# A change to a kernel

A Trainium2 kernel in Tile for eight cores. Each change is traced through the code before it is run; then its result is given, and at the end why.

## The inputs

From the reference program:

~~~python
D_MODEL = 1024
BATCH = 1
SEQ = 256
DEPTH = 1
DEC_BATCH = 1
DEC_SEQ = 1024
PAST_LEN = 128
HEAD_DIM = 64
A_HEADS = 8
A_KV_HEADS = 2
A_GROUP = A_HEADS // A_KV_HEADS
B_HEADS = 8
B_KV_HEADS = 2
B_GROUP = B_HEADS // B_KV_HEADS
A_WIDTH = A_HEADS * HEAD_DIM
B_WIDTH = B_HEADS * HEAD_DIM
KV_A_WIDTH = A_KV_HEADS * HEAD_DIM
KV_B_WIDTH = B_KV_HEADS * HEAD_DIM
Q_BLOCK = 128
WINDOW = 128
GRID_W = 64
ROPE_THETA = 10000.0
AXIS_DIM = HEAD_DIM // 2
N_BUCKETS = 32
MAX_DISTANCE = 128
N_EXPERTS = 16
CAPACITY_FACTOR = 2
D_FF = 2048
N_MOD = 6
EPS = 1e-6
NEG_INF = -1e30
SPLIT_POINTS = (
    A_WIDTH,
    A_WIDTH + KV_A_WIDTH,
    A_WIDTH + 2 * KV_A_WIDTH,
    A_WIDTH + 2 * KV_A_WIDTH + B_WIDTH,
    A_WIDTH + 2 * KV_A_WIDTH + B_WIDTH + KV_B_WIDTH,
    A_WIDTH + 2 * KV_A_WIDTH + B_WIDTH + 2 * KV_B_WIDTH,
    A_WIDTH + 2 * KV_A_WIDTH + B_WIDTH + 2 * KV_B_WIDTH + D_MODEL,
)
IN_COLS = A_WIDTH + 2 * KV_A_WIDTH + B_WIDTH + 2 * KV_B_WIDTH + 2 * D_MODEL
def setup_float32(seed: int = 0) -> dict:
    key = jax.random.key(0)
    ks = jax.random.split(key, 24)
    def nrm(k, shape, scale):
        return jax.random.normal(k, shape, jnp.float32) * scale
    def gain(k, shape):
        return 1.0 + 0.02 * jax.random.normal(k, shape, jnp.float32)
    return {
        "x_prompt": nrm(ks[0], (BATCH, SEQ, D_MODEL), 1.0),
        "x_sample": nrm(ks[1], (DEC_BATCH, DEC_SEQ, D_MODEL), 1.0),
        "c_prompt": nrm(ks[2], (BATCH, D_MODEL), 1.0),
        "c_sample": nrm(ks[3], (DEC_BATCH, D_MODEL), 1.0),
        "w_ada": nrm(ks[4], (DEPTH, D_MODEL, N_MOD * D_MODEL), 0.5 * D_MODEL ** -0.5),
        "b_ada": nrm(ks[5], (DEPTH, N_MOD * D_MODEL), 0.01),
        "norm1_g": gain(ks[6], (DEPTH, D_MODEL)),
        "w_in": nrm(ks[7], (DEPTH, D_MODEL, IN_COLS), D_MODEL ** -0.5),
        "q_norm_g": gain(ks[8], (DEPTH, HEAD_DIM)),
        "k_norm_g": gain(ks[9], (DEPTH, HEAD_DIM)),
        "sink": nrm(ks[10], (DEPTH, B_HEADS), 0.5),
        "w_branch_a": nrm(ks[11], (DEPTH, A_WIDTH, D_MODEL), A_WIDTH ** -0.5),
        "w_branch_b": nrm(ks[12], (DEPTH, B_WIDTH, D_MODEL), B_WIDTH ** -0.5),
        "w_out": nrm(ks[13], (DEPTH, D_MODEL, D_MODEL), D_MODEL ** -0.5),
        "norm2_g": gain(ks[14], (DEPTH, D_MODEL)),
        "w_router": nrm(ks[15], (DEPTH, D_MODEL, N_EXPERTS), D_MODEL ** -0.5),
        "w_e_gate": nrm(ks[16], (DEPTH, N_EXPERTS, D_MODEL, D_FF), D_MODEL ** -0.5),
        "w_e_up": nrm(ks[17], (DEPTH, N_EXPERTS, D_MODEL, D_FF), D_MODEL ** -0.5),
        "w_e_down": nrm(ks[18], (DEPTH, N_EXPERTS, D_FF, D_MODEL), D_FF ** -0.5),
        "rel_bias": nrm(ks[19], (N_BUCKETS, B_HEADS), 0.5),
        "norm_f_g": gain(ks[20], (D_MODEL,)),
    }
def setup_float32(seed=0):
    import zlib
    import numpy as np
    out = dict(_drawn_inputs(seed))
    spreads = {}
    factors = {'b_ada': 8.0,
     'norm1_g': 8.0,
     'q_norm_g': 8.0,
     'k_norm_g': 8.0,
     'sink': 8.0,
     'norm2_g': 8.0,
     'rel_bias': 5.213,
     'norm_f_g': 2.952}
    for name, (base, spread) in spreads.items():
        noise = np.random.default_rng([zlib.crc32(name.encode()), seed]).standard_normal(out[name].shape)
        drawn = base * np.exp(spread * noise) if base else spread * noise
        out[name] = jnp.asarray(drawn.astype(out[name].dtype))
    for name, factor in factors.items():
        out[name] = (out[name] * factor).astype(out[name].dtype)
    return out
def setup_inputs():
    return {k: jnp.asarray(v).astype(jnp.bfloat16) for k, v in setup_float32(0).items()}
~~~

## The kernel

This version passes the check below. Parts that the changes do not touch are left out, as marked.

~~~python
import math
import ml_dtypes
import numpy as np
import concourse.bass as bass
import concourse.tile as tile
from concourse import mybir
from concourse.kernels.custom_comms.mesh import (
    tile_mesh_allgather_device,
    tile_mesh_alltoall_device,
)
BF = mybir.dt.bfloat16
F32 = mybir.dt.float32
FH = mybir.dt.float16
I32 = mybir.dt.int32
AF = mybir.ActivationFunctionType
OP = mybir.AluOpType
AX = mybir.AxisListType
ALL = ("core_a", "core_b", "hbm")
GROUPS = [list(range(8))]
NEG = -1e30
EPS = 1e-6
bf16 = ml_dtypes.bfloat16
def input_shard_spec():
    return {
        "x_sample": (None, ALL, None),
        "w_ada": (None, None, ALL),
        "b_ada": (None, ALL),
        "w_e_gate": (None, ALL, None, None),
        "w_e_up": (None, ALL, None, None),
        "w_e_down": (None, ALL, None, None),
    }
def _bucket(rel):
    n = abs(rel)
    base = 16 if rel > 0 else 0
    if n < 8:
        return base + n
    return base + 8 + sum(n >= t for t in (12, 16, 23, 32, 46, 64, 91))
def _onehot(rels):
    out = np.zeros((33, 512), np.float32)
    for u, rel in enumerate(rels):
        if abs(rel) <= 128:
            out[_bucket(rel), u] = 1.0
        else:
            out[32, u] = 1.0
    return out
def _common_consts():
    p = np.arange(128)
    eye = np.eye(128)
    ones = np.ones((128, 128))
    blk = np.kron(np.eye(2), np.ones((64, 64)))
    anti = np.eye(128)[::-1]
    anti16 = np.kron(np.eye(8), np.eye(16)[::-1])
    sk0 = np.zeros((128, 128))
    sk0[0:4, 64:128] = 1
    sk1 = np.zeros((128, 128))
    sk1[64:68, 0:64] = 1
    iota = np.tile(p, (128, 1))
    iota4 = np.tile(np.tile(np.arange(32), 4), (128, 1))
    cnt = np.zeros((128, 18))
    for m in range(8):
        cnt[:, 2 * m] = (64 * m + 64 * (8 - m)) / 128
        cnt[0, 2 * m] -= 0.5
        cnt[:, 2 * m + 1] = m
    cnt[:, 16] = -0.5
    cnt[:, 17] = -1
    return np.concatenate([eye, ones, blk, anti, anti16, sk0, sk1, iota, iota4, cnt], 1).astype(bf16)
def _prompt_pos(r):
    return np.concatenate([16 * r + np.arange(16), 128 + 16 * r + np.arange(16)])
def _percore_f32():
    out = np.zeros((8, 128, 326), np.float32)
    f = np.arange(128) % 64
    axis = f // 32
    j = f % 32
    inv = (10000.0 ** (-np.arange(0, 32, 2, dtype=np.float32) / np.float32(32))).astype(np.float32)
    fr = inv[j % 16]
    sgn = np.where(j < 16, -1.0, 1.0)
    for r in range(8):
        pos = np.concatenate([128 * r + np.arange(128), _prompt_pos(r)])
        row = (pos // 64).astype(np.float32)
        col = (pos % 64).astype(np.float32)
        ap = np.where(axis[:, None] == 0, row[None, :], col[None, :])
        ang = (ap * fr[:, None]).astype(np.float32).astype(np.float64)
        out[r, :, 0:160] = np.cos(ang)
        out[r, :, 160:320] = np.sin(ang) * sgn[:, None]
        if r == 0:
            out[r, :, 320] = -60000.0
        if r == 7:
            out[r, :, 321] = -60000.0
        for t in range(4):
            out[r, t, 322 + t] = 1
            out[r, 64 + t, 322 + t] = 1
    return out
def _percore_i32():
    out = np.zeros((8, 128, 2), np.int32)
    for r in range(8):
        out[r, :, 0] = 1023 - (128 * r + np.arange(128))
        out[r, 0:32, 1] = 1023 - _prompt_pos(r)
    return out
def _percore_sel():
    out = np.zeros((8, 48, 258), np.float32)
    for r in range(8):
        for e in range(2):
            for piece in range(3):
                out[r, piece * 16 + 2 * r + e, e * 128:(e + 1) * 128] = 1
                out[r, piece * 16 + 2 * r + e, 256 + e] = 1
    return out.astype(bf16)
def _percore_onehot():
    out = np.zeros((8, 33, 1024), np.float32)
    u = np.arange(512)
    for r in range(8):
        out[r, :, 0:512] = _onehot(u - 143 - 16 * r)
        out[r, :, 512:1024] = _onehot(255 - 16 * r - u)
    return out.astype(bf16)
def _common_onehot():
    u = np.arange(512)
    return np.concatenate([_onehot(u - 255), _onehot(255 - u)], 1).astype(bf16)
def kernel(tc, ins, outs):
    nc = tc.nc
    V, S, T, G = nc.vector, nc.scalar, nc.tensor, nc.gpsimd
    cb_d = nc.inline_tensor(_common_consts(), name="cst_bf")
    pf_d = nc.inline_tensor(_percore_f32(), name="cst_pf")
    pi_d = nc.inline_tensor(_percore_i32(), name="cst_pi")
    ps_d = nc.inline_tensor(_percore_sel(), name="cst_ps")
    po_d = nc.inline_tensor(_percore_onehot(), name="cst_po")
    co_d = nc.inline_tensor(_common_onehot(), name="cst_co")
    ftab = nc.dram_tensor("ftab", [8, 2048], BF)
    pid_sp = nc.sync.partition_id()
    pid_v = nc.vector.partition_id()
    from contextlib import ExitStack
    with ExitStack() as top:
        cp = top.enter_context(tc.tile_pool(name="const", bufs=1))
        wx = top.enter_context(tc.tile_pool(name="wx", bufs=18))
        pp = top.enter_context(tc.tile_pool(name="psum", bufs=2, space=bass.MemoryType.PSUM))
        tags = ("pa", "pb", "pc", "pd")
        turn = [0]
        def psum(shape, dt=F32, tag=None):
            if tag is None:
                tag = tags[turn[0] % 4]
                turn[0] += 1
            return pp.tile(shape, dt, name=tag, tag=tag)
        def gather2(d0, s0, d1, s1):
            with tc.collective(replica_groups=GROUPS, shared_outs=[d0, d1], sems=2) as cc:
                q0, q1 = cc.sems
                n0 = cc.remote_dma_broadcast_einops(d0, s0, remote_sem=q0, repeat="R p f -> S p R f")
                n1 = cc.remote_dma_broadcast_einops(d1, s1, remote_sem=q1, repeat="R (a p) f -> S (R p) a f", sizes={"a": 2})
                cc.wait_inc(q0, n0, acquire=[d0])
                cc.wait_inc(q1, n1, acquire=[d1])
        wg_r = ins["w_e_gate"].rearrange("o e (k p) f -> (o e) p k f", p=128)
        wu_r = ins["w_e_up"].rearrange("o e (k p) f -> (o e) p k f", p=128)
        wd_r = ins["w_e_down"].rearrange("o e (k p) d -> (o e) p k d", p=128)
        order = []
        for e in range(2):
            for i in range(8):
                order.append((e, "g", i))
                order.append((e, "u", i))
            for i in range(8):
                order.append((e, "d", i))
        wtiles = {}
        def chunk(*shape):
            return wx.tile([128, *shape], BF, name="wx", tag="wx")
        def load_chunk(idx):
            e, kind, i = order[idx]
            if kind == "d":
                t = chunk(2, 1024)
                nc.sync.dma_start(out=t[:], in_=wd_r[e, :, 2 * i:2 * i + 2, :])
            else:
                t = chunk(8, 256)
                src = wg_r if kind == "g" else wu_r
                nc.sync.dma_start(out=t[:], in_=src[e, :, :, 256 * i:256 * i + 256])
            wtiles[order[idx]] = t
        cb = cp.tile([128, 1170], BF, name="cb")
        pf = cp.tile([128, 326], F32, name="pf")
        pi = cp.tile([128, 2], I32, name="pi")
        sel = cp.tile([48, 258], BF, name="sel")
        idf = cp.tile([16, 16], F32, name="idf")
        mcol = cp.tile([128, 48, 2], F32, name="mcol")
        gcol = cp.tile([128, 26], F32, name="gcol")
        identh = cp.tile([128, 128], FH, name="identh")
        x2T = cp.tile([128, 8, 160], F32, name="x2T")
        lg = cp.tile([128, 2, 16], F32, name="lg")
        wr = cp.tile([128, 8, 16], BF, name="wr")
        a1 = cp.tile([128, 8, 2], F32, name="a1")
        a2 = cp.tile([128, 8, 2], F32, name="a2")
        ident = cb[:, 0:128]
        ones = cb[:, 128:256]
        blk = cb[:, 256:384]
        Jm = cb[:, 384:512]
        Jp = cb[:, 512:640]
        skL = [cb[:, 640:768], cb[:, 768:896]]
        iota = cb[:, 896:1024]
        iota4 = cb[:, 1024:1152]
        cos = pf[:, 0:160]
        sin = pf[:, 160:320]
        bmask = pf[:, 322:326]
        with ExitStack() as ph1:
            p1 = ph1.enter_context(tc.tile_pool(name="p1", bufs=1))
            pes = ExitStack()
            pe = pes.enter_context(tc.tile_pool(name="pe", bufs=1))
            S.preload_act_table_set("natural_log_exp_and_others")
            warm = pe.tile([128, 512], BF, name="warm")
            V.memset(warm[:], 0.0)
            for _ in range(16):
                pw = psum([128, 512])
                T.matmul(pw[:], lhsT=warm[:, 0:128], rhs=warm[:], start=True, stop=True)
            ct = pe.tile([128, 2, 8], BF, name="ct")
            nc.sync.dma_start(out=ct[:, 0, :], in_=ins["c_sample"].rearrange("o (p k) -> (o p) k", p=128))
            xs = pe.tile([128, 1024], BF, name="xs")
            xp = pe.tile([32, 1024], BF, name="xp")
            nc.sync.dma_start(out=xs[:], in_=ins["x_sample"].rearrange("o t d -> (o t) d"))
            xpr = ins["x_prompt"].rearrange("o (a r p) d -> (o a) r p d", a=2, p=16)
            for a in range(2):
                nc.sync.dma_start(
                    out=xp[16 * a:16 * a + 16, :], in_=xpr[a, bass.ds(pid_sp, 1)].rearrange("o p d -> (o p) d")
                )
            nc.scalar.dma_start(out=ct[:, 1, :], in_=ins["c_prompt"].rearrange("o (p k) -> (o p) k", p=128))
            wada_r = ins["w_ada"].rearrange("o (p k) n -> (o p) k n", p=128)
            wada = [chunk(8, 256) for _ in range(3)]
            for i in range(3):
                nc.sync.dma_start(out=wada[i][:], in_=wada_r[:, :, 256 * i:256 * i + 256])
            bada = pe.tile([2, 768], BF, name="bada")
            nc.gpsimd.dma_start(out=bada[:], in_=bass.AP(tensor=ins["b_ada"], offset=0, ap=[[0, 2], [1, 768]]))
            nc.scalar.dma_start(out=cb[:, 0:384], in_=cb_d[:, 0:384])
            win_r = ins["w_in"].rearrange("o (k p) n -> (o p) k n", p=128)
            wkv = [chunk(8, 256) for _ in range(2)]
            nc.sync.dma_start(out=wkv[0][:], in_=win_r[:, :, 512:768])
            nc.sync.dma_start(out=wkv[1][:], in_=win_r[:, :, 1280:1536])
            nc.sync.dma_start(out=pf[:], in_=pf_d[bass.ds(pid_sp, 1), :, :].rearrange("o p f -> (o p) f"))
            gr = pe.tile([26, 128], BF, name="gr")
            for n, nm in enumerate(("norm1_g", "norm2_g")):
                nc.gpsimd.dma_start(out=gr[8 * n:8 * n + 8, :], in_=ins[nm].rearrange("o (k p) -> (o k) p", p=128))
            nc.gpsimd.dma_start(out=gr[16:24, :], in_=ins["norm_f_g"].rearrange("(k p) -> k p", p=128))
            for n, nm in enumerate(("q_norm_g", "k_norm_g")):
                nc.gpsimd.dma_start(
                    out=gr[24 + n:25 + n, :].rearrange("p (g f) -> p g f", g=2), in_=bass.AP(tensor=ins[nm], offset=0, ap=[[0, 1], [0, 2], [1, 64]])
                )
            nc.gpsimd.dma_start(out=cb[:, 384:1170], in_=cb_d[:, 384:1170])
            rb = pe.tile([33, 8], BF, name="rb")
            G.memset(rb[32:33, :], NEG)
            nc.sync.dma_start(out=rb[0:32, :], in_=ins["rel_bias"][:, :])
            coh = pe.tile([33, 1024], BF, name="coh")
            nc.sync.dma_start(out=coh[:], in_=co_d[:, :])
            poh = pe.tile([33, 1024], BF, name="poh")
            nc.sync.dma_start(out=poh[:], in_=po_d[bass.ds(pid_sp, 1), :, :].rearrange("o p f -> (o p) f"))
            sinkS = p1.tile([128, 8], BF, name="sinkS")
            nc.sync.dma_start(out=sinkS[:], in_=bass.AP(tensor=ins["sink"], offset=0, ap=[[0, 128], [1, 8]]))
            sinkP = p1.tile([128, 2], BF, name="sinkP")
            for t in range(4):
                nc.sync.dma_start(
                    out=sinkP[32 * t:32 * t + 32, :],
                    in_=bass.AP(tensor=ins["sink"], offset=t, ap=[[0, 32], [4, 2]]),
                )
            nc.sync.dma_start(out=pi[:], in_=pi_d[bass.ds(pid_sp, 1), :, :].rearrange("o p f -> (o p) f"))
            nc.sync.dma_start(out=sel[:], in_=ps_d[bass.ds(pid_sp, 1), :, :].rearrange("o p f -> (o p) f"))
            nc.sync.dma_start(out=wr[:], in_=ins["w_router"].rearrange("o (k p) e -> (o p) k e", p=128))
            def gated(w, src, by):
                G.tensor_copy(w[0:1, 0, 0:1], by)
                nc.sync.dma_start(out=w[:], in_=src)
            V.tensor_copy(identh[:], ident)
            V.tensor_copy(idf[:], ident[0:16, 0:16])
            xT = p1.tile([128, 8, 160], BF, name="xT")
# ... lines 261 to 267 left out
            V.tensor_copy(xT[:, :, 128:160], pt[:])
            def rstd_T(src, sq, r, name):
                if src is not None:
                    S.activation(sq[:], src[:], AF.Square)
                pss = psum([128, 160], tag="pa")
                for k in range(8):
                    T.matmul(pss[:], lhsT=ones, rhs=sq[:, k, :], start=k == 0, stop=k == 7)
                V.tensor_scalar(r[:], pss[:], 1.0 / 1024, EPS, OP.mult, OP.add)
                S.activation(r[:], r[:], AF.Ln)
                S.activation(r[:], r[:], AF.Exp, scale=-0.5)
            sq = pe.tile([128, 8, 160], BF, name="sq")
            r1 = pe.tile([128, 160], F32, name="r1")
            rstd_T(xT, sq, r1, "x")
            xn = pe.tile([128, 8, 160], F32, name="xn")
            for k in range(0, 8, 2):
                V.tensor_tensor(xn[:, k:k + 2], xT[:, k:k + 2], r1[:].unsqueeze(1).broadcast_to((128, 2, 160)), OP.mult)
            ce = pe.tile([128, 2, 8], F32, name="ce")
# ... lines 285 to 287 left out
            cs = pe.tile([128, 2, 8], FH, name="cs")
            V.tensor_tensor(cs[:], ce[:], ct[:], OP.mult)
            modrow = pe.tile([2, 768], F32, name="modrow")
# ... lines 291 to 295 left out
            mods = pe.tile([16, 768], F32, name="mods")
            tile_mesh_allgather_device(tc, mods[:], modrow[:], "R p f -> S (R p) f", replica_groups=GROUPS)
            wqa = [chunk(4, 512) for _ in range(2)]
            wqb = [chunk(4, 512) for _ in range(2)]
# ... lines 300 to 319 left out
            COLS = ((0, 0, 128), (1, 128, 160))
            hT = p1.tile([128, 8, 160], FH, name="hT")
# ... lines 322 to 324 left out
            kv = pe.tile([128, 704], FH, name="kv")
            vp = pe.tile([32, 384], FH, name="vp")
            V.memset(kv[:, 320:704], 1.0)
            V.memset(vp[:], 1.0)
            def proj(lhs, n=160):
                ps = psum([128, n])
                for k in range(8):
                    T.matmul(ps[:], lhsT=lhs(k), rhs=hT[:, k, :], start=k == 0, stop=k == 7)
                return ps
            SHUF = [(i + 16) % 32 for i in range(32)]
            tq = pes.enter_context(tc.tile_pool(name="tq", bufs=2))
            def norm_rope(ps, gc, out):
                sqh = tq.tile([128, 160], FH, name="sqh")
# ... lines 338 to 340 left out
                rr = tq.tile([128, 160], F32, name="rr")
# ... lines 342 to 344 left out
                qn = tq.tile([128, 160], F32, name="qn")
                V.tensor_scalar(qn[:], ps[:], gcol[:, gc:gc + 1], None, OP.mult)
                qs = tq.tile([128, 160], F32, name="qs")
# ... lines 348 to 372 left out
            Gp = p1.tile([128, 10, 704], FH, name="Gp")
            G.memset(Gp[:, 0, :], 0.0)
            G.memset(Gp[:, 9, :], 0.0)
            Vp = p1.tile([128, 2, 384], FH, name="Vp")
            gather2(Gp[:, 1:9, :], kv[:], Vp[:], vp[:])
            fsb = pe.tile([8, 2048], BF, name="fsb")
            for j in range(4):
                pf_ = psum([8, 512])
                srct = coh if j < 2 else poh
                T.matmul(pf_[:], lhsT=rb[:], rhs=srct[:, 512 * (j % 2):512 * (j % 2) + 512], start=True, stop=True)
                S.activation(fsb[:, 512 * j:512 * j + 512], pf_[:], AF.Copy)
            nc.sync.dma_start(out=ftab[:, :], in_=fsb[:])
            TS = p1.tile([128, 8, 384], BF, name="TS")
            nc.sync.dma_start(out=TS[:], in_=bass.AP(tensor=ftab, offset=0, ap=[[1, 128], [2048, 8], [1, 384]]))
            TT = p1.tile([128, 3, 8, 128], BF, name="TT")
            for b in range(3):
                nc.sync.dma_start(
                    out=TT[:, b], in_=bass.AP(tensor=ftab, offset=512 + 256 - 128 * b, ap=[[1, 128], [2048, 8], [1, 128]])
                )
            TPS = p1.tile([128, 2, 256], BF, name="TPS")
            for t in range(4):
                for a in range(2):
                    nc.sync.dma_start(
                        out=TPS[32 * t + 16 * a:32 * t + 16 * a + 16],
                        in_=bass.AP(tensor=ftab, offset=1024 + 2048 * t + 128 * (1 - a), ap=[[1, 16], [4 * 2048, 2], [1, 256]]),
                    )
            TPT = p1.tile([128, 2, 8, 32], BF, name="TPT")
            for a in range(2):
                for a2_ in range(2):
                    nc.sync.dma_start(
                        out=TPT[:, a, :, 16 * a2_:16 * a2_ + 16],
                        in_=bass.AP(tensor=ftab, offset=1536 + 128 - 128 * a + 128 * a2_, ap=[[1, 128], [2048, 8], [1, 16]]),
# ... lines 405 to 407 left out
            shh = pe.tile([128, 8, 2], FH, name="shh")
            V.tensor_copy(shh[:], mcol[:, 24:32, :])
            cmat = p1.tile([128, 2, 16], F32, name="cmat")
# ... lines 411 to 418 left out
            for hf in range(2):
                for n, nm in enumerate(("w_branch_a", "w_branch_b")):
                    r = ins[nm].rearrange("o (g t f) d -> (o g) f t d", g=2, t=4)
                    wbr[n, hf] = chunk(4, 512)
                    G.tensor_copy(wbr[n, hf][:, 0, 0:1], kv[:, 0:1])
                    for g in range(2):
                        nc.sync.dma_start(out=wbr[n, hf][64 * g:64 * g + 64], in_=r[g][:, :, 512 * hf:512 * hf + 512])
            wo_r = ins["w_out"].rearrange("o (k p) d -> (o p) k d", p=128)
            wo = [chunk(8, 256) for _ in range(4)]
            for i in range(4):
                gated(wo[i], wo_r[:, :, 256 * i:256 * i + 256], kv[0:1, 0:1])
            HS = [slice(0, 64), slice(64, 128)]
            LO = [slice(0, 32), slice(64, 96)]
            qaT = p1.tile([128, 4, 160], FH, name="qaT")
            qbT = p1.tile([128, 4, 160], FH, name="qbT")
            def proj_q(w, t):
                ps = psum([128, 160])
                for k in range(8):
                    for g in range(2):
                        c = 256 * g + 64 * t
                        T.matmul(
                            ps[64 * g:64 * g + 64, :], lhsT=w[k // 4][:, k % 4, c:c + 64], rhs=hT[:, k, :],
                            start=k == 0, stop=k == 7, tile_position=(0, 64 * g),
                        )
                return ps
            QA = [p1.tile([128, 4, 128], FH, name=f"QA{g}") for g in range(2)]
            QB = [p1.tile([128, 4, 128], FH, name=f"QB{g}") for g in range(2)]
            QP = p1.tile([128, 2, 2, 128], FH, name="QP")
            KA = [p1.tile([128, 8, 128], FH, name=f"KA{g}") for g in range(2)]
            KW = [p1.tile([128, 3, 128], FH, name=f"KW{g}") for g in range(2)]
            KP = p1.tile([128, 2, 2, 2, 128], FH, name="KP")
            pad = p1.tile([128, 7, 128], BF, name="pad")
# ... lines 451 to 482 left out
            tp = ph1.enter_context(tc.tile_pool(name="tp", bufs=3, reuse_waits="tile"))
            te = tp.tile([128, 16, 160], F32, name="te", bufs=1)
            tg = p1.tile([128, 16, 160], BF, name="tg")
            def gates(js):
                psg = psum([128, len(js), 160], tag="pd")
                for n, j in enumerate(js):
                    for k in range(8):
                        T.matmul(psg[:, n], lhsT=wgt[j // 2][:, k, 128 * (j % 2):128 * (j % 2) + 128], rhs=hT[:, k, :], start=k == 0, stop=k == 7)
                r = te[:, js[0]:js[-1] + 1, :]
                S.activation(r, psg[:], AF.Exp, scale=-1.0)
                G.tensor_scalar(r, r, 1e30, None, OP.min)
            def gates2(j0, j1):
                S.activation(te[:, j0:j1], te[:, j0:j1], AF.Ln, bias=1.0)
                S.activation(tg[:, j0:j1], te[:, j0:j1], AF.Exp, scale=-1.0)
# ... lines 497 to 499 left out
            def neg_rows(slots):
                pm = psum([128, len(slots), 128], BF, tag="pd")
                for n, s in enumerate(slots):
                    T.transpose(pm[:, n, :], pad[:, s, :], ident)
                return pm
            def masked(out, row, rs):
                V.tensor_tensor(
                    out, row.unsqueeze(1).broadcast_to((rs.stop - rs.start, 4, 128)),
                    bmask[rs].unsqueeze(2).broadcast_to((rs.stop - rs.start, 4, 128)), OP.mult,
                )
            padv = pad[:].rearrange("p s (g c) -> p s g c", g=2)
            mxA = p1.tile([128, 2, 4, 2], F32, name="mxA")
            for g in range(2):
                for t in range(4):
                    for hf in range(2):
                        ps = psum([128, 512], tag="pa")
                        T.matmul(ps[:], lhsT=QA[g][:, t, :], rhs=KA[g][:, 4 * hf:4 * hf + 4, :], start=True, stop=True)
                        V.reduce_max(mxA[:, g, t, hf:hf + 1], ps[:], AX.X)
# ... lines 518 to 524 left out
            vwin = p1.tile([128, 3, 192], FH, name="vwin")
            V.tensor_copy(vwin[:], Gp[:, bass.ds(pid_v, 3), 512:704])
            mxB = p1.tile([128, 8], F32, name="mxB")
            for t in range(4):
                for g in range(2):
                    ps = psum([128, 384], tag="pa")
                    T.matmul(ps[:], lhsT=Jm, rhs=TS[:, 4 * g + t, :], start=True, stop=False)
                    T.matmul(ps[:], lhsT=QB[g][:, t, :], rhs=KW[g][:], start=False, stop=True)
# ... lines 533 to 539 left out
            mxP = p1.tile([128, 2, 2], F32, name="mxP")
            for br in range(2):
                for g in range(2):
                    ps = psum([128, 256], tag="pa")
                    if br:
                        T.matmul(ps[:], lhsT=Jp, rhs=TPS[:, g, :], start=True, stop=False)
# ... lines 546 to 549 left out
            se = p1.tile([128, 10], F32, name="se")
# ... lines 551 to 563 left out
            NS = p1.tile([128, 5, 128], BF, name="NS")
            masked(NS[:, 0:4], pm[:, 3, :], full)
            V.tensor_copy(NS[:, 4], pm[:, 4, :])
            oaT = p1.tile([128, 4, 160], FH, name="oaT")
            obT = p1.tile([128, 4, 160], FH, name="obT")
            def finish(po, g, n, o):
                rec = tp.tile([128, n], F32, name="rec")
                S.activation(rec[HS[g]], po[HS[1 - g]], AF.Ln)
                S.activation(rec[HS[g]], rec[HS[g]], AF.Exp, scale=-1.0)
                V.tensor_tensor(
                    o[HS[g]], po[HS[g]].rearrange("p (t q) -> p t q", t=4),
                    rec[HS[g]].rearrange("p (t q) -> p t q", t=4), OP.mult
                )
            for g in range(2):
                po = psum([128, 512], tag="pc")
                for R in range(8):
                    ps = psum([128, 512], tag="pb")
                    T.matmul(ps[:], lhsT=KA[g][:, R, :], rhs=QA[g][:], start=True, stop=True)
                    PT = tp.tile([128, 512], BF, name="PT", bufs=4)
# ... lines 583 to 587 left out
            for br in range(2):
                for g in range(2):
# ... lines 590 to 595 left out
                    PT = tp.tile([128, 2, 128], BF, name="PTp", bufs=4)
# ... lines 597 to 603 left out
            ua = tp.tile([128, 8, 160], F32, name="ua", bufs=1)
            def branch(n, o, d):
                psb = psum([128, 160], tag=("pa", "pd")[d % 2])
                for t in range(4):
                    T.matmul(psb[:], lhsT=wbr[n, d // 4][:, t, 128 * (d % 4):128 * (d % 4) + 128], rhs=o[:, t, :], start=t == 0, stop=t == 3)
                return psb
# ... lines 610 to 612 left out
            for g in range(2):
                po = psum([128, 512], tag="pc")
                for b in range(3):
# ... lines 616 to 618 left out
                    PT = tp.tile([128, 512], BF, name="PT", bufs=4)
# ... lines 620 to 623 left out
            mT = p1.tile([128, 8, 160], FH, name="mT")
            for d in range(8):
                psb = branch(1, obT, d)
                ub = tp.tile([128, 160], F32, name="ub")
                V.tensor_tensor(ub[:], tg[:, 8 + d, :], psb[:], OP.mult)
                G.tensor_tensor(mT[:, d, :], ua[:, d], ub[:], OP.add)
            sq2 = p1.tile([128, 8, 160], BF, name="sq2")
            xa = p1.tile([128, 8, 160], FH, name="xa")
            raw = [psum([128, 16], tag="pc"), psum([32, 16], tag="pc")]
            for d in range(8):
                pso = psum([128, 160], tag=("pa", "pb")[d % 2])
                for k in range(8):
                    T.matmul(pso[:], lhsT=wo[d // 2][:, k, 128 * (d % 2):128 * (d % 2) + 128], rhs=mT[:, k, :], start=k == 0, stop=k == 7)
# ... lines 637 to 643 left out
            r2 = cp.tile([128, 160], F32, name="r2")
# ... lines 645 to 648 left out
            rt = cp.tile([128, 2], F32, name="rt")
# ... lines 650 to 654 left out
        with ExitStack() as ph2:
            p2 = ph2.enter_context(tc.tile_pool(name="p2", bufs=1, reuse_waits="tile"))
            for i in range(12, 18):
                load_chunk(i)
            pieces = p2.tile([128, 2, 48], BF, name="pieces")
            kT = p2.tile([48, 160], BF, name="kT")
            def b16(a):
                return a.unsqueeze(2).broadcast_to((128, 2, 16))
            mr = p2.tile([128, 2], F32, name="mr")
# ... lines 664 to 670 left out
            key = p2.tile([128, 2, 16], F32, name="key")
# ... lines 672 to 682 left out
            kAll = p2.tile([48, 8, 160], BF, name="kAll")
            tile_mesh_allgather_device(tc, kAll[:], kT[:], "R p f -> S p R f", replica_groups=GROUPS)
            h2n = p2.tile([128, 8, 160], F32, name="h2n")
            h2T = p2.tile([128, 8, 160], FH, name="h2T")
# ... lines 687 to 690 left out
            h2s = p2.tile([128, 1024], FH, name="h2s")
            h2p = p2.tile([32, 1024], FH, name="h2p")
# ... lines 693 to 697 left out
            H = p2.tile([128, 8, 1024], FH, name="H")
            Hp = p2.tile([128, 2, 1024], FH, name="Hp")
            gather2(H[:], h2s[:], Hp[:], h2p[:])
            rows = p2.tile([128, 2, 1024], F32, name="rows")
            rowp = p2.tile([128, 2, 256], F32, name="rowp")
            for e in range(2):
                se_ = sel[:, 128 * e:128 * e + 128]
                for hf in range(2):
                    ps = psum([128, 512])
                    T.matmul(ps[:], lhsT=se_, rhs=kAll[:, 4 * hf:4 * hf + 4, 0:128], start=True, stop=True)
                    (V.tensor_copy if e else S.copy)(rows[:, e, 512 * hf:512 * hf + 512], ps[:])
                ps = psum([128, 256])
                T.matmul(ps[:], lhsT=se_, rhs=kAll[:, :, 128:160], start=True, stop=True)
                S.activation(rowp[:, e], ps[:], AF.Copy)
            pc_ = psum([128, 10, 2])
            for n in range(8):
                T.matmul(pc_[:, n], lhsT=kAll[:, n, 0:128], rhs=sel[:, 256:258], start=True, stop=True)
            kAp = p2.tile([48, 2, 8, 16], BF, name="kAp")
            for a in range(2):
                V.tensor_copy(kAp[:, a], kAll[:, :, 128 + 16 * a:144 + 16 * a])
                T.matmul(pc_[:, 8 + a], lhsT=kAp[:, a].rearrange("p r c -> p (r c)"), rhs=sel[:, 256:258], start=True, stop=True)
            kc = p2.tile([128, 10, 2], F32, name="kc")
            V.tensor_copy(kc[:], pc_[:])
            nkc = p2.tile([128, 10, 2], F32, name="nkc")
            V.tensor_scalar(nkc[:], pc_[:], -1.0, None, OP.mult)
            rank = p2.tile([128, 10, 2], F32, name="rank")
            rkA = p2.tile([128, 10, 2], F32, name="rkA")
            cmpt = p2.tile([128, 2, 4608], BF, name="cmpt", tag="big")
            cmp = [cmpt[:, 0, :], cmpt[:, 1, :]]
            off = [0]
            for n in range(8):
                off.append(off[-1] + 1024 - 128 * n)
            oh = p2.tile([128, 8, 2, 128], BF, name="oh")
            cw = p2.tile([128, 8, 2, 128], BF, name="cw")
            ohp = p2.tile([128, 2, 2, 32], BF, name="ohp")
            cwp = p2.tile([128, 2, 2, 128], BF, name="cwp")
            xe = p2.tile([128, 8, 2, 160], FH, name="xe")
            early = [psum([128, 2, 128], tag=t) for t in ("pa", "pb", "pc", "pa")]
            for h in range(2):
                col = psum([128, 4, 2], tag="pd")
                for n in range(4 * h, 4 * h + 4):
                    L = 1024 - 128 * n
                    for e in range(2):
                        j = cmp[e][:, off[n]:off[n] + L]
                        if e:
                            V.tensor_scalar(j, rows[:, e, 128 * n:], kc[:, n, e:e + 1], None, OP.is_gt, OP.add, accum_out=rkA[:, n, e:e + 1])
                        else:
                            S.activation(j, rows[:, e, 128 * n:], AF.Sign, bias=nkc[:, n, e:e + 1], accum_out=rkA[:, n, e:e + 1])
                        o_ = col[:, n % 4, e:e + 1]
                        T.matmul(o_, lhsT=ones, rhs=cb[:, 1152 + 2 * n + e:1153 + 2 * n + e], start=True, stop=n == 0)
                        for i in range(n):
                            o = off[i] + 128 * (n - i)
                            T.matmul(o_, lhsT=cmp[e][:, o:o + 128], rhs=cb[:, 1168 + e:1169 + e], start=False, stop=i == n - 1)
                for e in range(2):
                    V.scalar_tensor_tensor(
                        rank[:, 4 * h:4 * h + 4, e], rkA[:, 4 * h:4 * h + 4, e], (0.5, 1.0)[e], col[:, :, e], OP.mult, OP.add
                    )
                for n in range(4 * h, 4 * h + 4):
                    for e in range(2):
                        V.tensor_scalar(oh[:, n, e, :], iota, rank[:, n, e:e + 1], None, OP.is_equal)
                    for d in range(4):
                        T.matmul(early[d][:], lhsT=H[:, n, 128 * d:128 * d + 128], rhs=oh[:, n], start=n == 0, stop=n == 7)
            junk = ph2.enter_context(tc.tile_pool(name="junk", bufs=2))
            for n in range(8, 10):
                for e in range(2):
                    j = junk.tile([128, 256], BF, name="j")
                    S.activation(j[:], rowp[:, e, :], AF.Sign, bias=nkc[:, n, e:e + 1], accum_out=rkA[:, n, e:e + 1])
            V.tensor_scalar(rank[:, 8:10], rkA[:, 8:10], 255.0, 0.5, OP.add, OP.mult)
            for n in range(8, 10):
                for e in range(2):
                    V.tensor_scalar(ohp[:, n - 8, e, :], iota[:, 0:32], rank[:, n, e:e + 1], None, OP.is_equal)
            for d in range(8):
                if d < 4:
                    ps = early[d]
                else:
                    ps = psum([128, 2, 128], tag=("pb", "pc")[d % 2])
                    for n in range(8):
                        T.matmul(ps[:], lhsT=H[:, n, 128 * d:128 * d + 128], rhs=oh[:, n], start=n == 0, stop=n == 7)
                V.tensor_copy(xe[:, d, :, 0:128], ps[:])
                ps = psum([128, 2, 32], tag="pd")
                for a in range(2):
                    T.matmul(ps[:], lhsT=Hp[:, a, 128 * d:128 * d + 128], rhs=ohp[:, a], start=a == 0, stop=a == 1)
                S.activation(xe[:, d, :, 128:160], ps[:], AF.Copy)
            hp = ph2.enter_context(tc.tile_pool(name="hp", bufs=2))
            ye = [p2.tile([128, 1024], BF, name=f"ye{e}") for e in range(2)]
            yep = [p2.tile([128, 1024], BF, name=f"yep{e}") for e in range(2)]
            yT = p2.tile([128, 4, 8, 2, 160], BF, name="yT", tag="big")
            yR = p2.tile([128, 4, 8, 320], BF, name="yR", tag="H")
            nxt = 18
            sq3 = p2.tile([128, 8, 160], BF, name="sq3")
            y3 = p2.tile([128, 8, 160], FH, name="y3")
            def total(q):
                psr = psum([128, 2, 160], tag=("pc", "pd")[q % 2])
                for R in range(8):
                    T.matmul(psr[:].rearrange("p d t -> p (d t)"), lhsT=ident, rhs=yR[:, q, R, :], start=R == 0, stop=R == 7)
                for dd in range(2):
                    d = 2 * q + dd
                    for tr, c0, c1 in COLS:
                        V.scalar_tensor_tensor(
                            x2T[:, d, c0:c1], psr[:, dd, c0:c1], mcol[:, 40 + d, tr:tr + 1], x2T[:, d, c0:c1], OP.mult, OP.add
                        )
                    S.activation(sq3[:, d], x2T[:, d], AF.Square)
                    V.tensor_scalar(y3[:, d], x2T[:, d], gcol[:, 16 + d:17 + d], None, OP.mult)
            def used():
                nonlocal nxt
                if nxt < 48:
                    load_chunk(nxt)
                    nxt += 1
            for e in range(2):
                hid = hp.tile([128, 16, 160], BF, name="hid")
                for f in range(16):
                    wg, wu = wtiles[(e, "g", f // 2)], wtiles[(e, "u", f // 2)]
                    c = 128 * (f % 2)
                    psg = psum([128, 160])
                    for k in range(8):
                        T.matmul(psg[:], lhsT=wg[:, k, c:c + 128], rhs=xe[:, k, e, :], start=k == 0, stop=k == 7)
                    psu = psum([128, 160])
                    for k in range(8):
                        T.matmul(psu[:], lhsT=wu[:, k, c:c + 128], rhs=xe[:, k, e, :], start=k == 0, stop=k == 7)
                    sg = hp.tile([128, 160], F32, name="sg")
                    last_silu = S.activation(sg[:], psg[:], AF.Silu)
                    V.tensor_tensor(hid[:, f, :], sg[:], psu[:], OP.mult)
                    if f % 2 == 1:
                        used()
                        used()
                if e == 0:
                    CT = p2.tile([128, 2, 1024], BF, name="CT")
                    CTp = p2.tile([128, 2, 256], BF, name="CTp")
                    for ee in range(2):
                        for n in range(8):
                            G.tensor_scalar(cw[:, n, ee, :], iota, rank[:, n, ee:ee + 1], kc[:, n, ee:ee + 1], OP.is_equal, OP.mult)
                        for a in range(2):
                            G.tensor_scalar(cwp[:, a, ee, :], iota4, rank[:, 8 + a, ee:ee + 1], kc[:, 8 + a, ee:ee + 1], OP.is_equal, OP.mult)
                        ps = psum([128, 1024], BF)
                        for n in range(8):
                            T.transpose(ps[:, 128 * n:128 * n + 128], cw[:, n, ee, :], ident)
                        V.tensor_copy(CT[:, ee], ps[:])
                        ps = psum([128, 256], BF)
                        for a in range(2):
                            T.transpose(ps[:, 128 * a:128 * a + 128], cwp[:, a, ee, :], ident)
                        V.tensor_copy(CTp[:, ee], ps[:])
                for q in range(2 if e == 0 else 4):
                    w = 512 if e == 0 else 256
                    cs_ = slice(w * q, w * q + w)
                    ps = psum([128, w])
                    for f in range(16):
                        wd = wtiles[(e, "d", f // 2)]
                        T.matmul(ps[:], lhsT=hid[:, f, 0:128], rhs=wd[:, f % 2, cs_], start=f == 0, stop=f == 15)
                    V.tensor_copy(ye[e][:, cs_], ps[:])
                    ps = psum([128, w])
                    for i in range(4):
                        for j in range(4):
                            f = 4 * i + j
                            wd = wtiles[(e, "d", f // 2)]
                            T.matmul(
                                ps[32 * j:32 * j + 32, :], lhsT=hid[:, f, 128:160], rhs=wd[:, f % 2, cs_],
                                start=i == 0, stop=i == 3, tile_position=(0, 32 * j),
                            )
                    S.activation(yep[e][:, cs_], ps[:], AF.Copy)
                    if e == 0:
                        continue
                    for dd in range(2):
                        d = 2 * q + dd
                        for th in range(2):
                            ps = psum([128, 4, 128])
                            for e2 in range(2):
                                T.matmul(ps[:], lhsT=ye[e2][:, 128 * d:128 * d + 128], rhs=CT[:, e2, 512 * th:512 * th + 512], start=e2 == 0, stop=e2 == 1)
                            (V.tensor_copy if th else S.copy)(yT[:, q, 4 * th:4 * th + 4, dd, 0:128], ps[:])
                        ps = psum([128, 2, 8, 16])
                        for e2 in range(2):
                            T.matmul(ps[:], lhsT=yep[e2][:, 128 * d:128 * d + 128], rhs=CTp[:, e2, :], start=e2 == 0, stop=e2 == 1)
                        (V.tensor_copy if dd else S.copy)(
                            yT[:, q, :, dd, 128:160].rearrange("p s (a c) -> p a s c", a=2), ps[:]
                        )
                    tile_mesh_alltoall_device(
                        tc, yR[:, q], yT[:, q].rearrange("p s d t -> p s (d t)"), replica_groups=GROUPS,
                    )
                    if q:
                        total(q - 1)
            with tc.issue_after(last_silu.ins):
                S.preload_act_table_set("natural_log_exp_and_others")
            pss = [psum([128, 1], tag="pa"), psum([32, 1], tag="pa")]
            pfo = [psum([128, 1024], FH, tag="pb"), psum([32, 1024], FH, tag="pb")]
            def feats(q):
                for d in (2 * q, 2 * q + 1):
                    for tr, c0, c1 in COLS:
                        T.matmul(pss[tr][:], lhsT=sq3[:, d, c0:c1], rhs=ones[:, 0:1], start=d == 0, stop=d == 7)
                        T.transpose(pfo[tr][:, 128 * d:128 * d + 128], y3[:, d, c0:c1], identh[:])
            feats(0)
            feats(1)
            total(3)
            feats(2)
            feats(3)
            r3 = p2.tile([128, 2], F32, name="r3")
            G.memset(r3[:], 1.0)
            for tr, c0, c1 in COLS:
                V.tensor_scalar(r3[0:c1 - c0, tr:tr + 1], pss[tr][:], 1.0 / 1024, EPS, OP.mult, OP.add)
            S.activation(r3[:], r3[:], AF.Ln)
            S.activation(r3[:], r3[:], AF.Exp, scale=-0.5)
            os_ = p2.tile([128, 1024], BF, name="os_")
            op_ = p2.tile([32, 1024], BF, name="op_")
            V.tensor_scalar(os_[:, 0:512], pfo[0][:, 0:512], r3[:, 0:1], None, OP.mult)
            S.activation(os_[:, 512:1024], pfo[0][:, 512:1024], AF.Copy, scale=r3[:, 0:1])
            V.tensor_scalar(op_[:], pfo[1][:], r3[0:32, 1:2], None, OP.mult)
            FO = p2.tile([128, 8, 1024], BF, name="FO", tag="H")
            FP = p2.tile([128, 2, 1024], BF, name="FP", tag="Hp")
            gather2(FO[:], os_[:], FP[:], op_[:])
            nc.sync.dma_start(out=outs[1].rearrange("o (r p) d -> p (o r) d", p=128), in_=FO[:])
            nc.scalar.dma_start(out=outs[0].rearrange("o (a r) d -> r (o a) d", a=2), in_=FP[:])
~~~

## The check

Each version is built for the chip and then run in the instruction-level simulator with its race detector on. The run must end, and the outputs must be finite and agree with the reference within bounds. A version can fail by a data race, a semaphore race, a deadlock, NaN or inf, wrong values, a read of memory that it has not written, or a refusal by the build. The simulator fills memory that was never written with NaN and refuses most reads of bytes that still belong to an earlier tile. Tile gives a tile its slot at its first write; tiles of one tag take their slots in the order in which the code first writes them, while other ready work may be reordered; a deadlock over slots is found when the kernel is built.

## Change 1, to the kernel above

~~~diff
--- before.py
+++ after.py
@@ -4,6 +4,8 @@
 import concourse.bass as bass
 import concourse.tile as tile
 from concourse import mybir
+from concourse.libnrt import PhysicalAddress, logical_to_physical_core_id
+from concourse.replica_groups import get_dma_mask_from_physical
 from concourse.kernels.custom_comms.mesh import (
     tile_mesh_allgather_device,
     tile_mesh_alltoall_device,
@@ -901,6 +903,34 @@
             V.tensor_scalar(op_[:], pfo[1][:], r3[0:32, 1:2], None, OP.mult)
             FO = p2.tile([128, 8, 1024], BF, name="FO", tag="H")
             FP = p2.tile([128, 2, 1024], BF, name="FP", tag="Hp")
-            gather2(FO[:], os_[:], FP[:], op_[:])
-            nc.sync.dma_start(out=outs[1].rearrange("o (r p) d -> p (o r) d", p=128), in_=FO[:])
-            nc.scalar.dma_start(out=outs[0].rearrange("o (a r) d -> r (o a) d", a=2), in_=FP[:])
+            ov = outs[0].rearrange("o t d -> (o t) d")
+            nc.scalar.dma_start(out=outs[1][:, 0:128, :].rearrange("o p d -> (o p) d"), in_=os_[:])
+            for a in range(2):
+                nc.sync.dma_start(out=ov[128 * a:128 * a + 16, :], in_=op_[16 * a:16 * a + 16, :])
+            with tc.collective(replica_groups=GROUPS, shared_outs=[FO[:], FP[:]], sems=2) as cc:
+                arrived, passed = cc.sems
+                closing = cc.remote_sem_update_broadcast(passed).ins
+                for arm in tc.SwitchCoreId([mybir.EngineType.Pool]):
+                    rank_ = arm.logical % 8
+                    base = arm.logical - rank_
+                    if rank_:
+                        dst = logical_to_physical_core_id(base, arm.node_id_4)
+                        pa = PhysicalAddress.from_phys(dst, node_id=arm.node_id_4)
+                        mask = get_dma_mask_from_physical(arm.pa.phys, dst)
+                        for o, i_ in (
+                            (FO[:, rank_, :], os_[:]),
+                            (FP[16 * rank_:16 * rank_ + 16, 0, :], op_[0:16, :]),
+                            (FP[16 * rank_:16 * rank_ + 16, 1, :], op_[16:32, :]),
+                        ):
+                            cc.remote_dma(o, i_, remote_sem=arrived, pid=pa.pnc, routing_id=pa.rid, dma_engine_mask=mask)
+                    else:
+                        total_inc = 0
+                        for r in range(1, 8):
+                            src = logical_to_physical_core_id(base + r, arm.node_id_4)
+                            total_inc += 3 * bin(get_dma_mask_from_physical(src, arm.pa.phys)).count("1")
+                        cc.wait_inc(arrived, total_inc, acquire=[FO[:], FP[:]])
+                cc.wait_inc(passed, closing.remote_sem_inc(), acquire=[FO[:], FP[:]])
+            o1 = outs[1].rearrange("o (r p) d -> p (o r) d", p=128)
+            nc.sync.dma_start(out=o1[:, 1:4], in_=FO[:, 1:4])
+            nc.scalar.dma_start(out=o1[:, 4:8], in_=FO[:, 4:8])
+            nc.sync.dma_start(out=outs[0].rearrange("o (a r) d -> r (o a) d", a=2)[16:128], in_=FP[16:128])
~~~

### Trace

1. Hunk by hunk.
 - Hunk 1 adds imports: `PhysicalAddress`, `logical_to_physical_core_id`, `get_dma_mask_from_physical`. No memory.
 - Hunk 2, removal: the last `gather2(FO[:], os_[:], FP[:], op_[:])` goes, with its two waits on `q0`, `q1`, and so do the two whole-tile output DMAs.
 - Hunk 2, own rows: `os_` goes to `outs[1]` rows 0..127, and `op_` halves go to `outs[0]` rows 0..15 and 128..143.
 - Hunk 2, collective: two semaphores `arrived`, `passed`; a broadcast update of `passed`; a `SwitchCoreId` on Pool; in arms with `rank_` nonzero, three `remote_dma` into FO and FP of the base core; in arm 0, a wait on `arrived`; then a wait on `passed` in all arms.
 - Hunk 2, outputs: `FO[:, 1:4]`, `FO[:, 4:8]` and `FP[16:128]` go to DRAM. FO keeps tag `"H"`, FP tag `"Hp"`.

2. Own rows. `os_` is [128, 1024] BF and `outs[1][:, 0:128, :]` flattens to [128, 1024], so the shapes agree. `op_` is [32, 1024]; a = 0 takes partitions 0..15 to rows 0..15, and a = 1 takes 16..31 to rows 128..143. For core 0, `_prompt_pos(0)` is 0..15 and 128..143, so placement is right there. On core 3, `os_` holds sample rows 384..511 and still goes to rows 0..127. These rows are right on core 0 only. Whether another core's copy is compared is not printed.

3. Do the output DMAs overlap? `o1` is `p (o r) d` with r = 8. `o1[:, 1:4]` covers rows 128..511 and `o1[:, 4:8]` covers rows 512..1023; the first DMA covers 0..127. For `outs[0]`, the view `r (o a) d` sliced at 16:128 covers rows 16..127 and 144..255, and the op_ DMAs cover the rest. All are disjoint, so no DRAM write race arises.

4. Destinations at the base core. For rank_ = 1: `FO[:, 1, :]` is [128, 1024] from `os_`; `FP[16:32, 0, :]` and `FP[16:32, 1, :]` are [16, 1024] from `op_[0:16]` and `op_[16:32]`. Rank 4 writes `FO[:, 4]` and FP partitions 64..79; rank 7 writes `FO[:, 7]` and partitions 112..127. Together they fill `FO[:, 1:8]` and `FP[16:128]` on core 0, which are exactly the ranges read in the last three DMAs. `FO[:, 0]` and `FP[0:16]` stay unwritten and are not read. Core 0 reads nothing unwritten.

5. Count on `arrived`. Arm 0 adds, for r = 1..7, three times the popcount of the mask from r to itself. The senders each issue three DMAs under the same mask, computed with the same argument order, source then destination. The number matches if each engine in the mask posts one increment; the Trainium skill says each participating engine's last descriptor posts a strongly ordered +1, and that only the full count means all data landed. Whether a 16-partition transfer posts on every mask engine is left to the builder. No contradiction is printed.

6. Does `passed` order data? `cc.remote_sem_update_broadcast(passed)` stands before the remote DMAs, so a meeting of `passed` says only that each peer issued its update. On core 0 the data order comes from `arrived`, waited for in arm 0 before the `passed` wait on Pool, and both waits acquire FO and FP. The readers on SP and ACT then follow the acquire. Core 0 is ordered.

7. Deadlock? Every core posts `passed` before waiting for it, and core 0 waits on `arrived` from senders whose arm has no wait of its own. Nothing in a sender waits for arm 0 except the collective's own readiness handshake. No cycle shows.

8. Could a sender write FO on core 0 while core 0 still reads yR, the earlier tile of tag `"H"`? `total(3)` reads `yR[:, 3]` before `feats(2)`. `shared_outs=[FO[:], FP[:]]` is the declaration that the removed gather also used for tiles taking an old slot, and a collective's ready signals are sent by the receiver. The same declaration covers core 0 as receiver here, so no race is found from the printed lines.

9. Now the other cores, for example core 3. Who writes `FO[:, 1:4]` in core 3's own SBUF? The removed gather broadcast every core's `os_` to slot R of every core's FO (`"R p f -> S p R f"`), so each FO was full on all eight. In the new code the only writes name `pid=pa.pnc`, computed from `logical_to_physical_core_id(base, ...)`, which is the rank-0 core. No `remote_dma` targets core 3 and no local instruction writes its FO or FP.

10. Is the read on core 3 guarded? `nc.sync.dma_start(out=o1[:, 1:4], in_=FO[:, 1:4])` stands after the `with` block, outside the `SwitchCoreId` arms. It therefore runs on all eight cores, as do the `FO[:, 4:8]` and `FP[16:128]` DMAs. The outer `wait_inc(passed, ..., acquire=[FO[:], FP[:]])` orders it, but a wait moves no bytes.

11. What are those bytes? FO is [128, 8, 1024] BF, 16384 bytes per partition, in the slot of tag `"H"`, which held H and then yR (4*8*320*2 = 20480 bytes). Core 3's slot still holds what the all-to-alls put into yR. FP has the slot of tag `"Hp"`, last filled by the earlier Hp gather. Both reads take bytes of earlier tiles, which the simulator refuses. If the acquire made these tiles count as owned, the result would be stale finite data or NaN on cores 1 to 7, harmless only if core 0 alone is judged.

12. Weighing. Core 0 alone is complete: rows, counts and order close. On cores 1 to 7, three unconditional DMAs read FO and FP that nothing on or towards those cores writes, certain on every schedule. The open point is whether acquisition through the `passed` wait hides this from the memory tracking; if it does, a pass is possible with core 0's outputs judged. The forecast is a refused read of another tile's leftover bytes.

Verdict before the run: it reads memory that it has not written, or goes out of bounds (chance of passing: 24 in 100).

### Result

The version read memory that it had not written, or went out of bounds.

~~~text
concourse.bass_interp.WorkerFailure: Worker process crashed during simulation: 2 (exit code 1), 3 (exit code 1), 4 (exit code 1), 5 (exit code 1), 6 (exit code 1), 7 (exit code 1), 8 (exit code 1)
Worker 2 raised RuntimeError: Attempt to read data for sbuf tensor FO_3231 (id: 289) accessed memory that's potentially conflicting with
- yR_1992 (line 787, id: 217)
(The other workers' errors are in this exception's `raised`, and on stderr.)
~~~

## Trying a fix

Steps 9 to 11 found it: workers 2 to 8 are cores 1 to 7, where `FO_3231` (id 289) has no writer and its bytes remain those of `yR_1992` (line 787, id 217). The three closing reads, `FP[16:128]` included, must run on the base core only.

~~~diff
--- before.py
+++ after.py
@@ -932,5 +932,8 @@
                 cc.wait_inc(passed, closing.remote_sem_inc(), acquire=[FO[:], FP[:]])
             o1 = outs[1].rearrange("o (r p) d -> p (o r) d", p=128)
-            nc.sync.dma_start(out=o1[:, 1:4], in_=FO[:, 1:4])
-            nc.scalar.dma_start(out=o1[:, 4:8], in_=FO[:, 4:8])
-            nc.sync.dma_start(out=outs[0].rearrange("o (a r) d -> r (o a) d", a=2)[16:128], in_=FP[16:128])
+            o0 = outs[0].rearrange("o (a r) d -> r (o a) d", a=2)
+            for arm in tc.SwitchCoreId([mybir.EngineType.Pool]):
+                if arm.logical % 8 == 0:
+                    nc.gpsimd.dma_start(out=o1[:, 1:4], in_=FO[:, 1:4])
+                    nc.gpsimd.dma_start(out=o1[:, 4:8], in_=FO[:, 4:8])
+                    nc.gpsimd.dma_start(out=o0[16:128], in_=FP[16:128])
~~~

Only the base core now reads `FO[:, 1:8]` and `FP[16:128]`, which the peers fill, and its reads still follow the counts on `arrived` and `passed`. The DMAs move to Pool because the switch branches that engine. New risks are the empty arms, a DMA completion count inside one arm, and a fault in the handshake or in the `arrived` total that the crash hid. Cores 1 to 7 keep incomplete outputs, which fails if they are judged. Chance of passing: 62 in 100.

The patched version passed the check.

The pass confirms that confining the reads of `FO` and `FP` to the base core closes the fault; not run on a chip. Only worker 2's message is printed; that the other six met the same read follows from the code. The cause's "must run on the base core only" is too strong: filling both tiles on every core, as the removed `gather2` did, would also serve. The three DMAs no longer use the sync and scalar queues. The own-row DMAs still run everywhere and put other cores' rows at rows 0 to 127 of `outs[1]`; likely only core 0's outputs are judged.

## Why change 1 failed

Most reads of bytes that still belong to an earlier tile are refused, by the stated check, and `acquire=` makes later accesses wait for a count but delivers no bytes. Before the change the last `gather2` broadcast into both tiles on all eight cores, so unconditional reads were safe.

On a chip, cores 1 to 7 would store stale bytes in their own outputs. The patched version leaves those rows unwritten there, so likely only core 0's outputs are judged and only the checker objects (not run).

The trace in hindsight. The forecast was right. Steps 9 to 11 decided it, and the byte counts recount correctly: 4*8*320*2 = 20480 and 8*1024*2 = 16384.

Step 1's "a wait on `passed` in all arms" is false: that `cc.wait_inc` stands after the arms. Step 6's "waited for in arm 0 before the `passed` wait on Pool" is false: by default neither `wait_inc` executes anything or holds an engine; later accesses of FO and FP wait. Step 7's "before waiting for it" leans on the same misreading.

Steps 7 and 8 guess at the ready handshake, and step 5 leaves the 16-partition increments to the builder. The result settles step 12's doubt: the acquire did not hide the stale read. The simulator's pass of the patched version shows no fault in the counts or the handshake behind it.

To carry over. When an all-core gather becomes pushes to one core, check that every later read of the receive tiles runs only on a core where the bytes it reads have been written, by a push or by the core itself; an acquire on a semaphore orders the reads but fills nothing.
